# A change to a kernel

A Trainium2 kernel in raw Bass. Each change is traced through the code before it is run; then its result is given, and at the end why.

## The inputs

From the reference program:

~~~python
D_MODEL = 1024
BATCH = 1
SEQ = 128
DEPTH = 1
DEC_BATCH = 1
DEC_SEQ = 512
PAST_LEN = 128
GRID_W = 64
D_MIX = D_MODEL
GLA_HEADS = 4
GLA_WIDTH = D_MIX // 2
GLA_DV = GLA_WIDTH // GLA_HEADS
GLA_DK = GLA_DV // 2
GLA_LOWRANK = 16
GLA_GATE_NORM = 16.0
GLA_CHUNK = 64
SGU_WIDTH = D_MIX - GLA_WIDTH
SGU_GROUPS = 4
SGU_CH = SGU_WIDTH // SGU_GROUPS
SGU_CHUNK = 128
N_EXPERTS = 16
EC_CAPACITY_FACTOR = 2
D_EXPERT = 2048
EPS = 1e-6
QK_W = GLA_HEADS * GLA_DK
OFF_Q = 0
OFF_K = OFF_Q + QK_W
OFF_V = OFF_K + QK_W
OFF_G = OFF_V + GLA_WIDTH
OFF_AF = OFF_G + GLA_WIDTH
OFF_AB = OFF_AF + GLA_LOWRANK
OFF_U = OFF_AB + GLA_LOWRANK
OFF_SV = OFF_U + SGU_WIDTH
D_IN = OFF_SV + SGU_WIDTH
kernel_name = "hybrid_gla_sgu_ecmoe_diffusion_step"
_drawn_inputs = setup_inputs
def setup_inputs(seed: int = 0) -> dict:
    key = jax.random.key(seed)
    ks = jax.random.split(key, 32)
    f32 = jnp.float32
    nrm = lambda i, shape, s: jax.random.normal(ks[i], shape, f32) * s
    st_shape = (DEC_BATCH, DEPTH, GLA_HEADS, GLA_DK, GLA_DV)
    return {
        "x_prompt": nrm(0, (BATCH, SEQ, D_MODEL), 1.0),
        "x_sample": nrm(1, (DEC_BATCH, DEC_SEQ, D_MODEL), 1.0),
        "state_gla_fwd": nrm(2, st_shape, 0.5),
        "state_gla_bwd": nrm(3, st_shape, 0.5),
        "c": nrm(4, (DEC_BATCH, D_MODEL), 1.0),
        "c_ctx": nrm(5, (D_MODEL,), 1.0),
        "ada_w": nrm(6, (DEPTH, D_MODEL, 6 * D_MODEL), 0.5 * D_MODEL ** -0.5),
        "ada_b": nrm(7, (DEPTH, 6 * D_MODEL), 0.02),
        "norm1_w": 1.0 + nrm(8, (DEPTH, D_MODEL), 0.02),
        "w_in": nrm(9, (DEPTH, D_MODEL, D_IN), D_MODEL ** -0.5),
        "gla_wa2_f": nrm(10, (DEPTH, GLA_LOWRANK, QK_W), GLA_LOWRANK ** -0.5),
        "gla_ba_f": nrm(11, (DEPTH, QK_W), 0.1),
        "gla_wa2_b": nrm(12, (DEPTH, GLA_LOWRANK, QK_W), GLA_LOWRANK ** -0.5),
        "gla_ba_b": nrm(13, (DEPTH, QK_W), 0.1),
        "gla_norm_w": 1.0 + nrm(14, (DEPTH, GLA_DV), 0.02),
        "sgu_norm_w": 1.0 + nrm(15, (DEPTH, SGU_WIDTH), 0.02),
        "sgu_ws": nrm(16, (DEPTH, SGU_GROUPS, SGU_CHUNK, SGU_CHUNK), SGU_CHUNK ** -0.5),
        "sgu_bs": 1.0 + nrm(17, (DEPTH, SGU_GROUPS, SGU_CHUNK), 0.02),
        "w_out": nrm(18, (DEPTH, D_MIX, D_MODEL), D_MIX ** -0.5),
        "norm2_w": 1.0 + nrm(19, (DEPTH, D_MODEL), 0.02),
        "router_w": nrm(20, (DEPTH, D_MODEL, N_EXPERTS), D_MODEL ** -0.5),
        "exp_w1": nrm(21, (DEPTH, N_EXPERTS, D_MODEL, D_EXPERT), D_MODEL ** -0.5),
        "exp_w3": nrm(22, (DEPTH, N_EXPERTS, D_MODEL, D_EXPERT), D_MODEL ** -0.5),
        "exp_w2": nrm(23, (DEPTH, N_EXPERTS, D_EXPERT, D_MODEL), D_EXPERT ** -0.5),
        "final_norm_w": 1.0 + nrm(24, (D_MODEL,), 0.02),
    }
def setup_inputs(seed=0):
    import zlib
    import numpy as np
    out = dict(_drawn_inputs(seed))
    spreads = {}
    factors = {'state_gla_fwd': 8.0,
     'state_gla_bwd': 8.0,
     'gla_norm_w': 8.0,
     'sgu_norm_w': 8.0,
     'sgu_bs': 8.0,
     'norm2_w': 8.0,
     'final_norm_w': 2.873}
    for name, (base, spread) in spreads.items():
        noise = np.random.default_rng([zlib.crc32(name.encode()), seed]).standard_normal(out[name].shape)
        drawn = base * np.exp(spread * noise) if base else spread * noise
        out[name] = __import__('jax').numpy.asarray(drawn.astype(out[name].dtype))
    for name, factor in factors.items():
        out[name] = (out[name] * factor).astype(out[name].dtype)
    return out
~~~

## The kernel

This version passes the check below. Parts that the changes do not touch are left out, as marked.

~~~python
from contextlib import ExitStack
import numpy as np
import concourse.bass as bass
from concourse import mybir
ALU = mybir.AluOpType
ACT = mybir.ActivationFunctionType
F32 = mybir.dt.float32
I32 = mybir.dt.int32
U32 = mybir.dt.uint32
AX_X = mybir.AxisListType.X
P = 128
D = 1024
KT = D // P
SAMPLE, PROMPT = 512, 128
TILES = (SAMPLE + PROMPT) // P
ST = SAMPLE // P
TOK = SAMPLE + PROMPT
# ... lines 18 to 23 stand in the diff
GROUPS = 4
EXPERTS = 16
FE = 2048
CAP_S, CAP_P = 2 * SAMPLE // EXPERTS, 2 * PROMPT // EXPERTS
SLOTS = CAP_S + CAP_P
GRID_W = 64
EPS = 1e-6
LAST = EXPERTS - 1
COL_QK, COL_V, COL_G, COL_A, COL_U, COL_SV = 0, 512, 1024, 1536, 1568, 2080
BANKS = 8
ADA_ORDER = list(range(12))
PAIRS = KT // 2
CHUNK_F = 4096
RING = 6
TRUNK_RING = 3
ZERO_PRODUCTS = 2
V_C, V_CCTX, V_ADAB, V_N1, V_BS, V_BA, V_GLAW, V_ROWS = 0, 8, 16, 64, 72, 76, 80, 81
C_ROWS = V_ADAB
# ... lines 42 to 44 left out
def shape_constants():
    j = np.arange(P)[:, None]
    i = np.arange(P)[None, :]
    same = (j // CH) == (i // CH)
# ... lines 49 to 51 left out
    keep = np.broadcast_to((np.arange(TOK) % CH != 0).astype(np.float32), (P, TOK))
    table = np.concatenate([ident, fwd, bwd, keep], axis=1).astype(np.float32)
    nf = D // 4
    omega = (1.0 / (np.float32(10000.0) ** (np.arange(nf, dtype=np.float32) / np.float32(nf)))).astype(np.float32)
    def emb(n):
        a = np.arange(n, dtype=np.float32)[:, None] * omega[None, :]
        return np.concatenate([np.sin(a), np.cos(a)], axis=-1).astype(np.float32)
    token = np.arange(SAMPLE)[None, :]
    row_of = (token // GRID_W == np.arange(SAMPLE // GRID_W)[:, None]).astype(np.float32)
    col_of = (token[:, 0:P] % GRID_W == np.arange(GRID_W)[:, None]).astype(np.float32)
    return table, np.concatenate([emb(SAMPLE // GRID_W), row_of], axis=1), np.concatenate([emb(GRID_W), col_of], axis=1)
FRONT = {("cvec",): 1, ("posC",): 4, ("posR", 0): 5, ("posR", 1): 6, ("posR", 2): 7, ("posR", 3): 0, ("vec",): 1, ("adaF", 0): 1, ("adaG", 0): 6,
         ("xT", 0): 2, ("adaF", 1): 7, ("xT", 1): 3, ("adaG", 1): 6, ("xT", 2): 4, ("xT", 3): 5, ("qkS", 0): 1, ("qkS", 1): 2, ("qkS", 2): 0,
         ("qkS", 3): 3, ("adaR", 1): 6, ("adaT", 1): 7, ("xT", 4): 4, ("xT", 5): 5, ("adaR", 2): 6, ("adaT", 2): 7, ("xTp", 0): 6,
         ("xTp", 1): 7, ("xT", 6): 4, ("xT", 7): 5, ("adaR", 3): 6, ("adaT", 3): 7}
SUMMED = range(4, 10)
PLACED = {("hT", ST - 1, 0): 1, ("hT", ST - 1, 1): 2, ("logit", ST - 2): 7, ("lgT", ST - 1): 4, ("logit", ST - 1): 5, ("mT", ST, 0): 7, ("mT", ST, 1): 3, ("pS",): 2, ("out", ST, 0): 0, ("out", ST, 1): 1,
          ("slotsS",): 7, ("g2",): 6, ("hT", ST, 0): 5, ("hT", ST, 1): 4, ("lgT", ST): 7, ("XS", 0): 2, ("XS", 1): 6, ("logit", ST): 5,
          ("pP",): 5, ("slots",): 5, ("XP",): 6}
# ... lines 71 to 77 stand in the diff
    names += [("u", 0), ("sum", 8)] + [("g1",)] + [("u", t) for t in range(1, TILES)]
    names += [(name, t) for t in range(2) for name in ("attF", "attB")]
    names += [("sv", 0), ("sum", 9), ("sv", 1), ("mix", 0), ("o", 0)] + [(name, t - i) for t in range(2, TILES) for i, name in enumerate(("sv", "mix"))]
    names += [("bias_two",), ("mT", 0, 0), ("mT", 0, 1)]
    for t in range(2, TILES + 1):
        if t < TILES:
            names += [("attF", t), ("attB", t)]
        if t == 2:
            names += [("mix", ST)]
        names += [("o", t - 1)] + ([("logit", t - 4)] if t >= 4 else []) + [("out", t - 2, 0)]
        if t == 2:
            names += [("bias",)]
        if t < TILES:
            names += [("mT", t - 1, 0), ("mT", t - 1, 1)]
        if t >= 3:
            names += [("hT", t - 3, 0), ("hT", t - 3, 1)]
        names += [("out", t - 2, 1)]
        if t >= 3:
            names += [("lgT", t - 3)]
    names += [("hT", ST - 1, 0), ("hT", ST - 1, 1), ("g2",), ("logit", ST - 2), ("lgT", ST - 1), ("logit", ST - 1)]
    names += [("mT", ST, 0), ("mT", ST, 1), ("pS",), ("out", ST, 0), ("slotsS",), ("out", ST, 1)]
    names += [("XS", 0), ("XS", 1), ("hT", ST, 0), ("hT", ST, 1), ("lgT", ST), ("logit", ST)]
# ... lines 100 to 102 left out
        bank = FRONT.get(name, PLACED.get(name))
# ... lines 104 to 108 left out
JOB, TRUNK_IN_BANK = job_numbers()
ROLES = [["R1_0"], ["R3_0"], ["R1_1"], ["R3_1"], ["R1_2"], ["R3_2"], ["Y_A"], ["Y_B"]]
ROLE_BANK = {role: b for b, roles in enumerate(ROLES) for role in roles}
# ... lines 112 to 115 left out
PART = 32
# ... lines 117 to 124 left out
CHUNK_OF = {c: n for n, (c, slot) in enumerate(TRUNK_CHUNKS)}
# ... lines 126 to 129 left out
    before = [i for i in range(n) if CHUNK_SLOT[i] == slot]
# ... lines 131 to 134 left out
def trunk_kernel(nc, x_prompt, x_sample, s0_f, s0_b, c, c_ctx, ada_w, ada_b, norm1_w, w_in, wa2_f, ba_f,
                 wa2_b, ba_b, gla_norm_w, sgu_norm_w, sgu_ws, sgu_bs, w_out, norm2_w, router_w, w1, w3, w2,
                 final_norm_w, table, pos_row, pos_col, y_prompt, y_sample, new_f, new_b):
    with ExitStack() as ctx:
# ... lines 139 to 143 left out
        consts = sb("consts", 3 * P + TOK)
# ... lines 145 to 147 left out
        keep = consts[:, 3 * P:3 * P + TOK]
        logit_parts = consts[:, 3 * P + 512:3 * P + TOK]
        vecs = sb("vecs", 96)
# ... lines 151 to 164 left out
        hT = feat[:].rearrange("p (k n) -> p k n", k=KT)
# ... lines 166 to 170 left out
        chunk_decay = sb("chunk_decay", HEADS * CHUNKS)[:].rearrange("p (h n) -> p h n", h=HEADS)
        up = TRUNK_RING * CHUNK_F
        q = ring[:, up:up + 2560].rearrange("p (h n) -> p h n", h=HEADS)
        k = ring[:, up + 2560:up + 5120].rearrange("p (h n) -> p h n", h=HEADS)
        v = ring[:, up + 5120:up + 7680].rearrange("p (t n) -> p t n", t=TILES)
        g = ring[:, up + 7680:up + 10240].rearrange("p (t n) -> p t n", t=TILES)
        att = ring[:, up + 10240:up + 11264].rearrange("p (b h n) -> p b h n", b=2, h=HEADS)
        twice_diag = ring[:, up + 11264:up + 11392]
        sum_turned = ring[:, up + 11392:up + 11648].rearrange("p (k n) -> p k n", k=KT)
        extra = {"first": ring[:, up + 4096:up + 8192], "second": ring[:, up + 8192:up + 12288]}
        pos_r = ring[0:SAMPLE // GRID_W, up:up + 1024]
        pos_c = ring[0:GRID_W, up + 1024:up + 1024 + 512 + P]
        both = sb("both", 15872)
        z = both[:, 0:2560]
        cum = both[:, 2560:5120]
        rem = both[:, 5120:7680]
        states = both[:, 0:5120].rearrange("p (n h e) -> p n h e", n=CHUNKS, h=HEADS)
        xn = both[:, 0:5120].rearrange("p (t d) -> p t d", t=TILES)
# ... lines 189 to 195 stand in the diff
        o_tok = both[:, 7680:8704].rearrange("p (b n) -> p b n", b=2)
        o_sq = both[:, 8704:9216]
        o_first = both[:, 7168:7680]
        out_tmp = both[:, 9216:10240].rearrange("p (b n) -> p b n", b=2)
        s = both[:, 10240:12800].rearrange("p (t n) -> p t n", t=TILES)
        gate1_sums = both[:, 10752:12800].rearrange("p (w d) -> p w d", w=2)
        ada_sums = both[:, 12800:14848].rearrange("p (b w n) -> p b w n", b=2, w=2)
        mixT = both[:, 12800:14848].rearrange("p (b k n) -> p b k n", b=2, k=KT)
        sgu_sq = both[:, 13824:14336]
        fin = both[:, 14336:14848].rearrange("p (h e) -> p h e", h=HEADS)
        ada_rows = both[:, 12800:13824].rearrange("p (b n) -> p b n", b=2)
        h2T = both[:, 14848:15872].rearrange("p (k n) -> p k n", k=KT)
        zeros = both[:, 14848:15360]
        wsT = both[:, 14848:15360].rearrange("p (g n) -> p g n", g=GROUPS)
        sgu_w = both[:, 15360:15872]
        half_rows = slice(PART, PART + EXPERTS)
        top_work = both[0:PART + EXPERTS, 10240:10496]
# ... lines 213 to 261 left out
        psum = ctx.enter_context(nc.psum_tensor("psum", [P, BANKS, 512], F32))
        xn2_dram = nc.dram_tensor("xn2_dram", [TOK, D], F32, kind="Internal").ap()
        acc_dram = nc.dram_tensor("acc_dram", [TOK, D], F32, kind="Internal").ap()
# ... lines 265 to 381 left out
        def bank(n):
            return psum[:, n % BANKS, :]
        def wait_filled(eng, n):
            eng.wait_ge(psum_filled[n % BANKS], n // BANKS + 1)
        def wait_stored(eng, n):
            eng.wait_ge(psum_stored[n % BANKS], n // BANKS + 1)
        def wait_bank_free(pe, n):
            if n >= BANKS:
                wait_stored(pe, n - BANKS)
        def filled(ins, n):
            ins.then_inc(psum_filled[n % BANKS], 1)
        def stored(ins, n):
            ins.then_inc(psum_stored[n % BANKS], 1)
# ... lines 395 to 451 left out
        vec_sources = [(V_C, c.rearrange("a (k n) -> (a k) n", n=P)), (V_CCTX, c_ctx.rearrange("(k n) -> k n", n=P)),
                       (V_ADAB, ada_b.rearrange("a (k n) -> (a k) n", n=P)), (V_N1, norm1_w.rearrange("a (k n) -> (a k) n", n=P)),
                       (V_BS, sgu_bs[0]), (V_GLAW, gla_norm_w),
                       (V_BA, ba_f.rearrange("a (h n) -> (a h) n", n=DK))]
        block = ctx.enter_context(nc.Block())
        @block.sync
        def _(sp):
# ... lines 459 to 464 left out
            for c, (piece, loaded) in enumerate(first_pieces):
                if c == 0:
                    for kt, owns in enumerate(((ada_first_loaded, ada_first_loaded), (ada_second_loaded, loaded))):
                        for half, own in enumerate(owns):
                            sp.dma_start(piece.rearrange("p (k s n) -> p k s n", k=KT, s=2)[:, :, half, P * kt:P * (kt + 1)],
                                         ada_k[:, :, D * half + P * kt:D * half + P * (kt + 1)]).then_inc(own, 16)
                for half, own in enumerate((ada_shift_loaded[c], loaded) if c > 0 else ()):
# ... lines 472 to 487 left out
            for n, ((name, col), slot) in enumerate(TRUNK_CHUNKS):
# ... lines 489 to 494 left out
                if n == 5:
                    sp.dma_start(consts[:, P:], table[:, P:3 * P + TOK]).then_inc(consts_loaded, 16)
# ... lines 497 to 529 left out
            for i, t in enumerate(OUT_ORDER):
# ... lines 531 to 538 left out
        def _(pool):
            nc.gpsimd.memset(zeros, 0.0).then_inc(zeros_ready, 1)
            nc.gpsimd.memset(silu_c, 0.0).then_inc(silu_c_zeroed, 1)
            nc.gpsimd.memset(a_up, 0.0).then_inc(wa_zeroed, 1)
            pool.wait_ge(wa_zeroed, 1)
            pool.wait_ge(mod_ready, PAIRS)
            for gr in range(4):
                lo = gr * PART
                pool.dma_start(a_up[lo:lo + LOWRANK, :, 0:DK], wa2_f[0].rearrange("r (h n) -> r h n", n=DK)).then_inc(wa_loaded, 16)
                pool.dma_start(a_up[lo + LOWRANK:lo + 2 * LOWRANK, :, DK:P], wa2_b[0].rearrange("r (h n) -> r h n", n=DK))\
                    .then_inc(wa_loaded, 16)
            pool.dma_start(w_a, in_k[:, :, COL_A:COL_A + 2 * LOWRANK]).then_inc(wa_loaded, 16)
            pool.dma_start(router, router_w[0].rearrange("(p k) e -> p k e", k=KT)).then_inc(router_loaded, 16)
            for i, src in enumerate((norm2_w[0], ada_b[0, 128 * SHIFT2:128 * SHIFT2 + D], ada_b[0, 128 * SCALE2:128 * SCALE2 + D])):
                pool.dma_start(vecs2[:, i, :], src.rearrange("(p k) -> p k", k=KT)).then_inc(vecs2_loaded, 16)
            pool.dma_start(sgu_w, sgu_norm_w.to_broadcast([P, 512])).then_inc(sguw_loaded, 16)
# ... lines 555 to 563 left out
            def double_diagonal(t):
                wait_stored(pool, JOB["attF", t])
                wait_stored(pool, JOB["attB", t])
                nc.gpsimd.tensor_tensor(att[:, t % 2, :, :], att[:, t % 2, :, :], twice_diag[:, None, :].to_broadcast([P, HEADS, P]), ALU.mult)\
# ... lines 568 to 578 left out
            def clear_gate2(half):
# ... lines 580 to 582 left out
                lo = 128 * GATE2 + 512 * half
                for w in range(2):
                    pool.dma_start(gate2_sums(half, w)[0:1, :], ada_b[:, lo:lo + 512]).then_inc(gate2_bias_loaded[half], 16)
# ... lines 586 to 599 left out
            cols = [slice(half * 512, (half + 1) * 512) for half in range(2)]
# ... lines 601 to 608 left out
            pool.indirect_dma_start(out=xe_rows[0:CAP_S, :], out_offset=None, in_=xn2_dram[0:SAMPLE, :],
# ... lines 610 to 614 left out
            pool.dma_start(final_w, final_norm_w.rearrange("(a n) -> a n", a=1).to_broadcast([P, D])).then_inc(final_loaded, 16)
# ... lines 616 to 620 left out
            for half in range(2):
                pool.dma_start(final_half[half * CAP_S:(half + 1) * CAP_S, :],
                               final_norm_w[512 * half:512 * (half + 1)].rearrange("(a n) -> a n", a=1).to_broadcast([CAP_S, 512]))\
# ... lines 624 to 652 left out
        def _(pe):
            def ada_product(c5, steps=range(2)):
# ... lines 655 to 659 left out
                for i in steps:
                    for gr in range(4):
                        kt = 4 * i + gr
                        mm = nc.tensor.matmul(bank(n)[gr * PART:(gr + 1) * PART, :], silu_c[:, kt, :], w[:, kt, :],
                                              start=(i == 0), stop=(i == 1))
                if i == 1:
                    filled(mm, n)
            def ada_first_product(half):
# ... lines 668 to 674 left out
                for i in range(2):
                    for gr in range(4):
                        kt = 4 * i + gr
                        mm = nc.tensor.matmul(bank(n)[gr * PART:(gr + 1) * PART, 0:2 * P], silu_c[:, kt, :], w[:, kt, :, half * P:(half + 1) * P],
                                              start=(i == 0), stop=(i == 1))
                filled(mm, n)
            def ada_first_turn(half):
# ... lines 682 to 687 left out
                filled(mm, n)
            def ada_turn(c5):
# ... lines 690 to 694 left out
                filled(mm, n)
            def sum_rows(c5):
# ... lines 697 to 699 left out
                for gr in range(4):
                    w, half = (0 if gr // 2 == c5 % 2 else 1), gr % 2
                    mm = nc.tensor.matmul(bank(n)[gr * PART:(gr + 1) * PART, 0:256], ones.to_broadcast([P, PART]),
                                          ada_sums_of(c5)[:, w, half * 256:(half + 1) * 256], start=True, stop=True)
                filled(mm, n)
            def project(name, col, tiles=range(TILES)):
                w = wait_trunk_chunk(pe, CHUNK_OF["in", col])
                for t in tiles:
                    n = JOB[name, t]
                    wait_bank_free(pe, n)
                    for kt in range(KT):
                        mm = nc.tensor.matmul(bank(n), hT[:, kt, t * P:(t + 1) * P], w[:, kt, :],
                                              start=(kt == 0), stop=(kt == KT - 1))
                    filled(mm, n)
# ... lines 714 to 721 left out
            filled(nc.tensor.transpose(bank(n)[:, 0:C_ROWS], vec_rows[0:C_ROWS, :], ident[0:C_ROWS, 0:C_ROWS]), n)
            pe.wait_ge(pos_loaded, 32)
            n = JOB["posC",]
            filled(nc.tensor.matmul(bank(n), pos_c[:, 512:512 + P], pos_c[:, 0:512], start=True, stop=True), n)
            for t in range(ST):
                n = JOB["posR", t]
                filled(nc.tensor.matmul(bank(n), pos_r[:, 512 + P * t:512 + P * (t + 1)], pos_r[:, 0:512], start=True, stop=True), n)
            def turn_x(kt):
# ... lines 730 to 733 left out
                filled(mm, n)
            def turn_x_prompt(half):
# ... lines 736 to 740 left out
                filled(mm, n)
            w = chunk(CHUNK_SLOT[CHUNK_OF["in", COL_QK]]).rearrange("p (k n) -> p k n", k=KT)
            def qk_sample(m, kt):
                if kt == 0:
                    wait_bank_free(pe, JOB["qkS", m])
                return nc.tensor.matmul(bank(JOB["qkS", m]), w[:, kt, m * P:(m + 1) * P], hT[:, kt, 0:SAMPLE],
# ... lines 747 to 750 left out
            filled(nc.tensor.transpose(bank(n)[:, 0:V_ROWS], vec_rows[0:V_ROWS, :], ident[0:V_ROWS, 0:V_ROWS]), n)
# ... lines 752 to 778 left out
            for m in range(4):
                for kt in (6, 7):
                    wait_stored(pe, JOB["xT", kt])
                    mm = qk_sample(m, kt)
                filled(mm, JOB["qkS", m])
            pe.wait_ge(hp_dve, 2)
            pe.wait_ge(hp_act, 2)
            n = JOB["qkP",]
            wait_bank_free(pe, n)
            for m in range(4):
                for kt in range(KT):
                    mm = nc.tensor.matmul(bank(n)[:, m * P:(m + 1) * P], w[:, kt, m * P:(m + 1) * P], hT[:, kt, SAMPLE:TOK],
                                          start=(kt == 0), stop=(kt == KT - 1))
            filled(mm, n)
            pe.wait_ge(ws_loaded, 16)
            n = JOB["wsT",]
            wait_bank_free(pe, n)
            for gr in range(GROUPS):
# ... lines 797 to 822 stand in the diff
            sum_rows(6)
            pe.wait_ge(kdT_ready, 1)
            kdT = rem.rearrange("p (h n) -> p h n", h=HEADS)
            for t in range(TILES):
                if t == 2:
                    sum_rows(7)
                n = JOB["kd", t]
                wait_bank_free(pe, n)
                for hd in range(HEADS):
                    mm = nc.tensor.transpose(bank(n)[:, hd * P:(hd + 1) * P], kdT[:, hd, t * P:(t + 1) * P], ident)
                filled(mm, n)
            for t in range(TILES):
                jobs = (JOB["ds", 2 * t], JOB["ds", 2 * t + 1])
                wait_stored(pe, JOB["v", t])
                wait_stored(pe, JOB["kd", t])
                for n in jobs:
                    wait_bank_free(pe, n)
                for hd in range(HEADS):
                    for half, n in enumerate(jobs):
                        rows = slice(half * CH, (half + 1) * CH)
                        mm = nc.tensor.matmul(bank(n)[:, hd * P:(hd + 1) * P], kd[rows, t, hd, :],
                                              v[rows, t, hd * P:(hd + 1) * P], start=True, stop=True)
                        if hd == HEADS - 1:
                            filled(mm, n)
            def gate2_products():
# ... lines 848 to 850 left out
                for half in range(2):
                    for w in range(2):
                        at = PART * (2 * half + w)
                        mm = nc.tensor.matmul(bank(n)[at:at + PART, :], ones.to_broadcast([P, PART]), gate2_sums(half, w), start=True, stop=True)
                filled(mm, n)
            def attention(t):
# ... lines 857 to 859 left out
                for hd in range(HEADS):
                    for d, n in enumerate(jobs):
                        mm = nc.tensor.matmul(bank(n)[:, hd * P:(hd + 1) * P], k[d * DK:(d + 1) * DK, hd, t * P:(t + 1) * P],
                                              q[d * DK:(d + 1) * DK, hd, t * P:(t + 1) * P], start=True, stop=True)
                        if hd == HEADS - 1:
                            filled(mm, n)
            def gla_out(t):
# ... lines 867 to 869 left out
                for hd in range(HEADS):
                    o = bank(n)[:, hd * P:(hd + 1) * P]
                    vh = v[:, t, hd * P:(hd + 1) * P]
                    nc.tensor.matmul(o, att[:, t % 2, hd, :], vh, start=(hd == 0), stop=False, skip_group_check=True)
                for hd in range(HEADS):
                    o = bank(n)[:, hd * P:(hd + 1) * P]
                    for half in range(2):
                        ck = 2 * t + half
                        mm = nc.tensor.matmul(o[half * CH:(half + 1) * CH, :], q[:, hd, ck * CH:(ck + 1) * CH],
                                              states[:, ck, hd, :], start=False, stop=True, skip_group_check=True)
                filled(mm, n)
            def mix_channels(t):
# ... lines 882 to 884 left out
                for gr in range(GROUPS):
                    mm = nc.tensor.matmul(bank(n)[:, gr * P:(gr + 1) * P], wsT[:, gr, :],
                                          s_vn(t)[:, gr * P:(gr + 1) * P], start=True, stop=True)
                filled(mm, n)
            def gate1_products():
# ... lines 890 to 892 left out
                for w in range(2):
                    for half in range(2):
                        at = PART * (2 * w + half)
                        mm = nc.tensor.matmul(bank(n)[at:at + PART, :], ones.to_broadcast([P, PART]), gate1_sums[:, w, half * 512:(half + 1) * 512],
                                              start=True, stop=True)
                filled(mm, n)
# ... lines 899 to 920 left out
            def mix_turn(t):
                pe.wait_ge(o_ready, t + 1)
                pe.wait_ge(s_ready, t + 1)
                for half in range(2):
# ... lines 925 to 929 left out
                    filled(mm, n)
            def mix_out(t, half, behind=None):
# ... lines 932 to 940 left out
                filled(mm, n)
            def by_row(rows):
                return rows.rearrange("p (m k) -> p k m", k=KT)
            def route_turn(t):
                pe.wait_ge(x1_ready, t + 1)
                for half in range(2):
                    n = JOB["hT", t, half]
# ... lines 948 to 951 left out
                    filled(mm, n)
            def route_parts(t):
                n = JOB["lgT", t]
                wait_bank_free(pe, n)
                wait_stored(pe, JOB["hT", t, 0])
                wait_stored(pe, JOB["hT", t, 1])
                for i in range(2):
                    for gr in range(4):
                        kt = 4 * i + gr
                        mm = nc.tensor.matmul(bank(n)[gr * PART:(gr + 1) * PART, 0:P], router_amp[:, kt].rearrange("p w e -> p (w e)"), h2T[:, kt, :],
                                              start=(i == 0), stop=(i == 1))
                filled(mm, n)
            def route_sum(t):
# ... lines 965 to 968 left out
                filled(nc.tensor.matmul(bank(n)[:, 0:EXPERTS], logit_parts, group_sum[:, w * EXPERTS:(w + 1) * EXPERTS], start=True, stop=True), n)
            def route_bias_sums():
# ... lines 971 to 974 left out
                filled(mm, n)
            def route_bias():
# ... lines 977 to 979 left out
                for w in range(2):
                    mm = nc.tensor.matmul(bank(n)[:, w * EXPERTS:(w + 1) * EXPERTS], ident[0:2, w:w + 1].to_broadcast([2, P]), bias_two,
                                          start=True, stop=True)
                filled(mm, n)
# ... lines 984 to 1014 left out
            spare_products("hT", (ST, 0), 1)
# ... lines 1016 to 1021 left out
            filled(mm, n)
            def sample_slots():
# ... lines 1024 to 1026 left out
                filled(nc.tensor.transpose(bank(n)[:, 0:EXPERTS], top_rows[:, 0, :], ident[0:EXPERTS, 0:EXPERTS]), n)
# ... lines 1028 to 1031 left out
            for half in range(2):
# ... lines 1033 to 1038 left out
                filled(mm, n)
# ... lines 1040 to 1042 left out
            def prompt_probs():
# ... lines 1044 to 1046 left out
                filled(nc.tensor.transpose(bank(n)[0:EXPERTS, 0:P], probs[:, ST, 0:EXPERTS], ident), n)
            def all_slots():
# ... lines 1049 to 1053 left out
                filled(mm, n)
            def prompt_rows():
# ... lines 1056 to 1061 left out
                filled(mm, n)
# ... lines 1063 to 1159 left out
        def _(act):
# ... lines 1161 to 1168 left out
            act.dma_start(vec_rows[V_BA:V_BA + HEADS, DK:P], ba_b.rearrange("a (h n) -> (a h) n", n=DK)).then_inc(vecs_loaded, 16)
# ... lines 1170 to 1181 left out
            nc.scalar.activation(silu_c[:, :, 0:2], vecs[:, V_C:V_C + 16].rearrange("p (w k) -> p k w", w=2), ACT.Silu)\
# ... lines 1183 to 1196 left out
            for c in range(PAIRS):
# ... lines 1198 to 1205 left out
                stored(nc.scalar.activation(hT[:, kt, 0:SAMPLE], bank(n), ACT.Identity, bias=mod[:, shift1(kt), 0:1],
# ... lines 1207 to 1215 left out
                if c == 2:
                    n = JOB["xTp", 0]
                    wait_filled(act, n)
                    stored(nc.scalar.copy(hT[:, 0:4, SAMPLE:TOK], bank(n).rearrange("p (k n) -> p k n", k=4)), n)
            for half in range(2):
                wait_stored(act, JOB["xTp", half])
                for kt in (4 * half, 4 * half + 2):
                    ins = nc.scalar.activation(hT[:, kt, SAMPLE:TOK], hT[:, kt, SAMPLE:TOK], ACT.Identity, bias=mod[:, shift1(kt), 1:2],
                                               scale=amp1[:, kt, 1:2])
                ins.then_inc(hp_act, 1)
            for m in range(5):
                n = JOB["qkS", m] if m < 4 else JOB["qkP",]
                wait_filled(act, n)
                for mm in ([m] if m < 4 else range(4)):
                    dst, scale = (q, DK ** -0.5) if mm < 2 else (k, 1.0)
                    for hh in range(2):
                        for half in range(2):
                            src = bank(n)[hh * DK:(hh + 1) * DK, :] if m < 4 else bank(n)[hh * DK:(hh + 1) * DK, mm * P:(mm + 1) * P]
                            hd = 2 * (mm % 2) + hh
                            lo, hi = (0, SAMPLE) if m < 4 else (SAMPLE, TOK)
                            ins = nc.scalar.activation(dst[half * DK:(half + 1) * DK, hd, lo:hi], src, ACT.Copy, scale=scale)
# ... lines 1237 to 1240 left out
            wait_stored(act, JOB["zP",])
# ... lines 1242 to 1256 left out
            nc.scalar.activation(chunk_decay, stats[:, 40:80].rearrange("p (h n) -> p h n", h=HEADS), ACT.Exp,
# ... lines 1258 to 1262 left out
            for t in range(TILES):
                n = JOB["kd", t]
                wait_filled(act, n)
                stored(nc.scalar.copy(kd[:, t, :, :], bank(n).rearrange("p (h n) -> p h n", h=HEADS)), n)
            act.wait_ge(qe_ready, 1)
            act.wait_ge(ke_ready, 1)
            for ck in range(CHUNKS):
                n = JOB["ds", ck]
                wait_filled(act, n)
                src = bank(n).rearrange("p (h e) -> p h e", h=HEADS)
                if ck < SCH:
                    moves = [(slice(0, DK), ck + 1)] * (ck + 1 < SCH) + [(slice(DK, P), ck - 1)] * (ck > 0)
                    dsts = [(rows, states[rows, to, :, :]) for rows, to in moves]
                elif ck == SCH:
                    dsts = [(slice(0, DK), states[0:DK, SCH + 1, :, :]), (slice(DK, P), fin[DK:P, :, :])]
                else:
                    dsts = [(slice(0, DK), fin[0:DK, :, :]), (slice(DK, P), states[DK:P, SCH, :, :])]
                for rows, dst in dsts:
                    ins = nc.scalar.copy(dst, src[rows])
# ... lines 1282 to 1295 left out
            def mix_store(t):
# ... lines 1297 to 1303 left out
                stored(nc.scalar.activation(mixT[:, t % 2, 0:4, :], bank(n).rearrange("p (k n) -> p k n", k=4), ACT.Identity,
                                            bias=0.0, scale=vecs[:, V_GLAW:V_GLAW + 1]), n)
# ... lines 1306 to 1324 left out
            def h2_store(t):
                n = JOB["hT", t, 0]
# ... lines 1327 to 1358 left out
            for half in range(2):
                own = slice(2 * half * PART, (2 * half + 1) * PART)
                for to in (2 * half, 2 * half + 1):
                    nc.scalar.copy(gate2_s[PART * to:PART * (to + 1)], bank(n)[own])
                own = slice((2 * half + 1) * PART, (2 * half + 2) * PART)
# ... lines 1364 to 1397 left out
            for i, t in enumerate(OUT_ORDER):
# ... lines 1399 to 1411 left out
        def _(dve):
# ... lines 1413 to 1422 left out
            stored(nc.vector.tensor_copy(vecs[:, 0:C_ROWS], bank(n)[:, 0:C_ROWS]), n)
# ... lines 1424 to 1432 left out
            stored(nc.vector.tensor_copy(vecs[:, C_ROWS:V_ROWS], bank(n)[:, C_ROWS:V_ROWS]), n)
# ... lines 1434 to 1442 left out
            def sum_ada(c5):
# ... lines 1444 to 1446 left out
                rows = chunk(slot).rearrange("p (k n) -> p k n", k=KT)
# ... lines 1448 to 1454 left out
                for kt in range(KT):
                    for w in range(2):
# ... lines 1457 to 1460 left out
                        if kt == 0 and c5 >= 6:
                            ins = nc.vector.tensor_scalar(sums[:, w, :], rows[:, kt, :], scale, None, ALU.mult)
                        else:
                            ins = nc.vector.scalar_tensor_tensor(sums[:, w, :], rows[:, kt, :], scale, sums[:, w, :], ALU.mult, ALU.add)
                        ins.then_inc(ada_step, 1)
            def store_sum(c5):
                base, i = (SHIFT2, 1) if c5 < 8 else (SCALE2, 2)
                own, other = (slice(64 * half, 64 * half + 64) for half in (c5 % 2, 1 - c5 % 2))
# ... lines 1469 to 1479 left out
            ada_bias = vecs[:, V_ADAB:V_ADAB + 2 * KT].rearrange("p (s k) -> p s k", s=2)
            for half in range(2):
# ... lines 1482 to 1487 left out
                nc.vector.tensor_tensor(two, two, ada_bias[:, :, half, None].to_broadcast([P, 2, 2]), ALU.add)\
                    .then_inc(mod_summed if half else mod_first_summed, 1)
                dve.wait_ge(mod_summed if half else mod_first_summed, 1)
                nc.vector.scalar_tensor_tensor(amp1[:, half, :], two[:, 1, :], 1.0, vecs[:, V_N1 + half:V_N1 + half + 1].to_broadcast([P, 2]),
# ... lines 1492 to 1495 left out
            stored(nc.vector.tensor_scalar(hT[:, 1, 0:SAMPLE], bank(n), amp1[:, 1, 0:1], mod[:, shift1(1), 0:1], ALU.mult, ALU.add), n)
            for c in range(1, PAIRS):
# ... lines 1498 to 1504 left out
                nc.vector.tensor_tensor(four, four, ada_bias[:, :, 2 * c:2 * c + 2, None].to_broadcast([P, 2, 2, 2]), ALU.add)\
                    .then_inc(mod_summed, 1)
                dve.wait_ge(mod_summed, c + 1)
                ks = slice(2 * c, 2 * c + 2)
                nc.vector.scalar_tensor_tensor(amp1[:, ks, :], four[:, 1], 1.0, vecs[:, V_N1 + 2 * c:V_N1 + 2 * c + 2, None].to_broadcast([P, 2, 2]),
                                               ALU.add, ALU.mult).then_inc(mod_ready, 1)
                dve.wait_ge(mod_ready, c + 1)
                kt = 2 * c + 1
                n = JOB["xT", kt]
                wait_filled(dve, n)
                stored(nc.vector.tensor_scalar(hT[:, kt, 0:SAMPLE], bank(n), amp1[:, kt, 0:1], mod[:, shift1(kt), 0:1], ALU.mult, ALU.add), n)
                if c == 1:
                    dve.wait_ge(x_squared, TILES)
                    mean_recip(stats[:, 9:10], stats[:, 4:5], D, x_recip)
                    dve.wait_ge(x_rs, 2)
                    nc.vector.tensor_scalar(xn[:, ST, :], x[:, ST, :], stats[:, 14:15], None, ALU.mult).then_inc(xn_prompt_ready, 1)
                if c == 2:
                    n = JOB["xTp", 1]
                    wait_filled(dve, n)
                    stored(nc.vector.tensor_copy(hT[:, 4:8, SAMPLE:TOK], bank(n).rearrange("p (k n) -> p k n", k=4)), n)
            for half in range(2):
                wait_stored(dve, JOB["xTp", half])
                for kt in (4 * half + 1, 4 * half + 3):
# ... lines 1528 to 1537 stand in the diff
                n = JOB["zS", hd]
                wait_filled(dve, n)
                stored(nc.vector.tensor_scalar(z3[:, hd, 0:SAMPLE], bank(n), vecs[:, V_BA + hd:V_BA + hd + 1], None, ALU.add), n)
            n = JOB["zP",]
            wait_filled(dve, n)
            for hd in range(HEADS):
                ins = nc.vector.tensor_scalar(z3[:, hd, SAMPLE:TOK], bank(n)[:, hd * P:(hd + 1) * P],
                                              vecs[:, V_BA + hd:V_BA + hd + 1], None, ALU.add)
            stored(ins, n)
            nc.vector.memset(ones, 1.0).then_inc(ones_ready, 1)
            sum_ada(4)
            dve.wait_ge(consts_loaded, 16)
            dve.wait_ge(z_ln, 1)
            link(nc.vector.scalar_tensor_tensor(z, z, 0.0, rem, ALU.min, ALU.subtract))
            for hd in range(HEADS):
                ins = nc.vector.tensor_tensor_scan(cum3[:, hd, :], keep, z3[:, hd, :], 0.0, ALU.mult, ALU.add)
            link(ins)
            cum4 = cum.rearrange("p (m n) -> p m n", n=CH)
            z4 = z.rearrange("p (m n) -> p m n", n=CH)
            rem4 = rem.rearrange("p (m n) -> p m n", n=CH)
            total = stats[:, 40:80]
            link(nc.vector.tensor_copy(total, cum4[:, :, CH - 1]))
            tot_b = stats[:, 40:80, None].to_broadcast([P, HEADS * CHUNKS, CH])
            link(nc.vector.tensor_tensor(cum4[DK:P], tot_b[DK:P], cum4[DK:P], ALU.subtract))
            nc.vector.tensor_tensor(cum4[DK:P], cum4[DK:P], z4[DK:P], ALU.add).then_inc(cum_ready, 1)
            dve.wait_ge(cum_ready, 1)
            nc.vector.tensor_tensor(rem4, tot_b, cum4, ALU.subtract).then_inc(rem_ready, 1)
            q2 = q.rearrange("p h n -> p (h n)")
            k2 = k.rearrange("p h n -> p (h n)")
            wait_stored(dve, JOB["qkP",])
# ... lines 1568 to 1589 left out
            def advance(rows, dst, src, ck):
                for hd in range(HEADS):
                    ins = nc.vector.scalar_tensor_tensor(dst[rows, hd, :], src[rows, hd, :], chunk_decay[rows, hd, ck:ck + 1],
                                                         dst[rows, hd, :], ALU.mult, ALU.add)
                return ins
            lower, upper = slice(0, DK), slice(DK, P)
# ... lines 1596 to 1600 left out
            def mask(t):
                for name, m in (("attF", mask_f), ("attB", mask_b)):
# ... lines 1603 to 1608 left out
                    stored(nc.vector.copy_predicated(att[:, t % 2, :, :], m[:, None, :].to_broadcast([P, HEADS, P]),
                                                     bank(n).rearrange("p (h n) -> p h n", h=HEADS)), n)
            def head_norm(t):
# ... lines 1612 to 1614 left out
                link(nc.vector.tensor_reduce(stats[:, 104:108], squares.rearrange("p (g n) -> p g n", g=HEADS), AX_X, ALU.add))
                mean_recip(stats[:, 104:108], stats[:, 104:108], DV, o_recip)
                dve.wait_ge(o_rs, t + 1)
                o3 = ot.rearrange("p (g n) -> p g n", g=HEADS)
                link(nc.vector.tensor_tensor(o3, o3, stats[:, 108:112, None].to_broadcast([P, HEADS, P]), ALU.mult))
# ... lines 1620 to 1624 left out
            def mix_store(t):
# ... lines 1626 to 1629 left out
                for gr in range(GROUPS):
                    cols = slice(gr * P, (gr + 1) * P)
                    ins = nc.vector.scalar_tensor_tensor(s[:, t, cols], sgu_sq[:, cols], vecs[:, V_BS + gr:V_BS + gr + 1],
# ... lines 1633 to 1635 left out
            def second_amps():
                link(nc.vector.scalar_tensor_tensor(amp2, mod[:, SCALE2:SCALE2 + KT, :], 1.0,
                                                    vecs2[:, 0, :, None].to_broadcast([P, KT, 2]), ALU.add, ALU.mult))
                dve.wait_ge(router_loaded, 16)
                for w in range(2):
                    ins = nc.vector.tensor_tensor(router_amp[:, :, w, :], router, amp2[:, :, w:w + 1].to_broadcast([P, KT, EXPERTS]), ALU.mult)
                ins.then_inc(router_amp_ready, 1)
            dve.wait_ge(sguw_loaded, 16)
            for t in range(TILES):
# ... lines 1645 to 1651 left out
                nc.vector.tensor_tensor(sv3, sv3, stats[:, 84:88, None].to_broadcast([P, GROUPS, P]), ALU.mult)\
# ... lines 1653 to 1655 left out
                if t == 1:
# ... lines 1657 to 1661 left out
                    nc.vector.tensor_tensor(fold.rearrange("p (a n) -> p a n", a=2), ident[:, None, 0:CAP_S].to_broadcast([P, 2, CAP_S]),
                                            ident[:, None, CAP_S:P].to_broadcast([P, 2, CAP_S]), ALU.add).then_inc(fold_ready, 1)
            def residual(t, half):
                w = 0 if t < ST else 1
                n = JOB["out", t, half]
                cols = slice(half * 512, (half + 1) * 512)
# ... lines 1668 to 1677 left out
            def store_route(t):
                n = JOB["hT", t, 1]
# ... lines 1680 to 1695 left out
            def sum_gate2(half, first, end):
# ... lines 1697 to 1701 left out
                rows = chunk(slot).rearrange("p (k n) -> p k n", k=KT)
                for kt in range(first, end):
                    for w in range(2):
# ... lines 1705 to 1707 left out
                        nc.vector.scalar_tensor_tensor(gate2_sums(half, w), rows[:, kt, :], silu_c[:, kt, w:w + 1], gate2_sums(half, w),
# ... lines 1709 to 1742 left out
            def softmax(lo, hi):
                n = hi - lo
                part = logits[:, lo:hi]
                top = stats[:, 112 + lo:112 + hi]
                link(nc.vector.tensor_reduce(top, part, AX_X, ALU.max))
                nc.vector.tensor_tensor(part, part, top[:, :, None].to_broadcast([P, n, EXPERTS]), ALU.subtract).then_inc(max_ready, 1)
                dve.wait_ge(exp_ready, 1 if lo == 0 else 2)
                total = stats[:, 120 + lo:120 + hi]
                link(nc.vector.tensor_reduce(total, part, AX_X, ALU.add))
                link(nc.vector.reciprocal(total, total))
                nc.vector.tensor_tensor(probs[:, lo:hi, 0:EXPERTS], part, total[:, :, None].to_broadcast([P, n, EXPERTS]), ALU.mult)\
                    .then_inc(probs_ready, 1)
            def top_round(work, r, name=None, last=False):
                eight = slice(8 * r, 8 * r + 8)
                rows = slice(0, work.shape[0])
                values = work if name is None else bank(JOB[name,])[rows, 0:work.shape[1]]
                if name is not None:
                    wait_filled(dve, JOB[name,])
                link(nc.vector.max(top_val[rows, eight], values))
                ins = nc.vector.max_index(top_at[rows, eight], top_val[rows, eight], values)
# ... lines 1763 to 1765 left out
                ins = nc.vector.match_replace(out=work, in_to_replace=top_val[rows, eight], in_values=values, imm_value=-1.0)
# ... lines 1767 to 1784 left out
            nc.vector.tensor_scalar(top_rows[:, 0, 0:CAP_S], top_at[half_rows, CAP_S - 1::-1], float(SAMPLE // 2), None, ALU.add)
# ... lines 1786 to 1794 left out
            xe_parts = ((slice(0, CAP_S), 0), (slice(CAP_S, SLOTS), 1))
            def modulate(src, half, own, parts=xe_parts):
                kt = slice(4 * half, 4 * half + 4)
                first, end = parts[0][0].start, parts[-1][0].stop
                src = src[:, 0:4 * (end - first)].rearrange("p (k n) -> p k n", k=4)
                for slots, w in parts:
                    shape = [P, 4, slots.stop - slots.start]
                    ins = nc.vector.tensor_tensor(xe[:, kt, slots], src[:, :, slots.start - first:slots.stop - first],
                                                  amp2[:, kt, w:w + 1].to_broadcast(shape), ALU.mult)
                own(ins)
                for slots, w in parts:
                    shape = [P, 4, slots.stop - slots.start]
                    ins = nc.vector.tensor_tensor(xe[:, kt, slots], xe[:, kt, slots],
                                                  mod[:, SHIFT2 + 4 * half:SHIFT2 + 4 * half + 4, w:w + 1].to_broadcast(shape), ALU.add)
# ... lines 1809 to 1822 left out
            for i in (0, 4):
                to = CAP_S if i == 0 else 0
                ins = nc.vector.tensor_scalar(top_rows[:, i, to:to + CAP_P], top_at[0:EXPERTS, CAP_S:SLOTS], float(SAMPLE), None, ALU.add)
# ... lines 1826 to 1828 left out
            for part in range(PARTS - 1):
                nc.vector.scalar_tensor_tensor(top_rows[:, 5 + part, :].rearrange("p (a n) -> p a n", a=4),
                                               top_rows[:, 0, None, part * PART:(part + 1) * PART].to_broadcast(shape), 4.0, quarter_at.to_broadcast(shape),
                                               ALU.mult, ALU.add)
            shape = [EXPERTS, 2, CAP_S]
            nc.vector.scalar_tensor_tensor(top_rows[:, 8, :].rearrange("p (a n) -> p a n", a=2), top_rows[:, 0, None, 0:CAP_S].to_broadcast(shape),
                                           2.0, quarter_at[:, 0:2, 0:1].to_broadcast(shape), ALU.mult, ALU.add)
            shape = [EXPERTS, 4, CAP_P]
            for twice in range(2):
                at = slice(twice * CAP_P, (twice + 1) * CAP_P)
                nc.vector.scalar_tensor_tensor(top_rows[:, 7, :].rearrange("p (a n) -> p a n", a=4)[:, :, at],
                                               top_rows[:, 0, None, CAP_S:SLOTS].to_broadcast(shape), 4.0, quarter_at.to_broadcast(shape),
# ... lines 1841 to 1857 left out
            slots = slice(CAP_S, SLOTS)
            link(nc.vector.tensor_tensor(xe[:, :, slots], src, amp2[:, :, 1:2].to_broadcast([P, KT, CAP_P]), ALU.mult))
            stored(nc.vector.tensor_tensor(xe[:, :, slots], xe[:, :, slots],
                                           mod[:, SHIFT2:SHIFT2 + KT, 1:2].to_broadcast([P, KT, CAP_P]), ALU.add), n)
# ... lines 1862 to 1866 left out
            def scale_tiles():
# ... lines 1868 to 1871 left out
                for i, t in enumerate(OUT_ORDER):
# ... lines 1873 to 1894 left out
            def expert_work(expert, last=False):
# ... lines 1896 to 1913 left out
                else:
# ... lines 1915 to 1919 left out
                    kinds = ((slice(0, CAP_S), 0), (slice(CAP_S, PADDED), 1))
                    for slots, w in kinds:
                        shape = [P, KT, slots.stop - slots.start]
                        ins = nc.vector.tensor_tensor(xe[:, :, slots], xe[:, :, slots], amp2[:, :, w:w + 1].to_broadcast(shape), ALU.mult)
                    link_expert(ins)
                    for slots, w in kinds:
                        shape = [P, KT, slots.stop - slots.start]
                        ins = nc.vector.tensor_tensor(xe[:, :, slots], xe[:, :, slots], mod[:, SHIFT2:SHIFT2 + KT, w:w + 1].to_broadcast(shape),
# ... lines 1928 to 1932 left out
                for odd in range(2):
                    rows = slice(2 * PART * odd, 2 * PART * (odd + 1))
                    ins = nc.vector.scalar_tensor_tensor(y_pair[:, odd, :], y_b[rows], prob_now[rows, 1:2], gate2_p[rows], ALU.mult, ALU.mult)
                role_stored(ins, "Y_B")
                wait_role_stored(dve, "Y_B", expert)
                for half in range(2):
                    rows, cols = slice(PART * half, PART * (half + 1)), slice(512 * half, 512 * (half + 1))
                    dst = last_y_p if last else y[CAP_S:PADDED]
                    ins = nc.vector.tensor_tensor(dst[:, cols], y_pair[rows, 0, :], y_pair[rows, 1, :], ALU.add)
# ... lines 1942 to 1947 left out
                for half in range(2):
                    rows, cols = slice(CAP_S * half, CAP_S * (half + 1)), slice(512 * half, 512 * (half + 1))
                    ins = nc.vector.scalar_tensor_tensor(y[0:CAP_S, cols], y_a[rows], prob_now[rows, 0:1], gate2_s[rows], ALU.mult, ALU.mult)
# ... lines 1951 to 1960 left out
_OUTS = [(1, PROMPT, D), (1, SAMPLE, D), (1, 1, HEADS, DK, DV), (1, 1, HEADS, DK, DV)]
def kernel(**inputs):
# ... lines 1963 to 1973 left out
    for i, shape in enumerate(_OUTS):
# ... lines 1975 to 1978 left out
~~~

## The check

Each version is built for the chip and then run in the instruction-level simulator with its race detector on. The run must end, and the outputs must be finite and agree with the reference within bounds. A version can fail by a data race, a semaphore race, a deadlock, NaN or inf, wrong values, a read of memory that it has not written, or a refusal by the build. The simulator fills memory that was never written with NaN and refuses most reads of bytes that still belong to an earlier tile.

## Change 1, to the kernel above

~~~diff
--- before.py
+++ after.py
@@ -18,6 +18,7 @@
 HEADS, DK, DV = 4, 64, 128
 CH = 64
 CHUNKS = TOK // CH
+BLOCK = TOK // 4
 SCH = SAMPLE // CH
 LOWRANK = 16
 GATE_NORM = 16.0
@@ -71,7 +72,7 @@
 def job_numbers():
     names = list(FRONT)
     names += [("qkP",), ("wsT",)]
-    names += [("aS",), ("aP",)] + [("zS", h) for h in range(HEADS)] + [("zP",)]
+    names += [("a",)] + [("zS", h) for h in range(HEADS)] + [("zP",)]
     names += [("v", t) for t in range(TILES)]
     names += [("g", t) for t in range(TILES)] + [("sum", 6)]
     names += [("kd", 0), ("kd", 1), ("sum", 7)] + [("kd", t) for t in range(2, TILES)] + [("ds", n) for n in range(CHUNKS)]
@@ -189,7 +190,7 @@
         gate1_rows = both[:, 5120:7168].rearrange("p (w d) -> p w d", w=2)
         kd = both[:, 7680:10240].rearrange("p (t h d) -> p t h d", t=TILES, h=HEADS)
         a_up = both[:, 7680:8192].rearrange("p (h n) -> p h n", h=HEADS)
-        aT = both[:, 8192:8832]
+        aT = both[:, 8192:8192 + BLOCK]
         w_a = both[:, 8832:9088].rearrange("p (k n) -> p k n", k=KT)
         vec_rows = both[:, 9088:9216]
         ws = both[:, 9216:9728].rearrange("p (g n) -> p g n", g=GROUPS)
@@ -797,26 +798,29 @@
                 mm = nc.tensor.transpose(bank(n)[:, gr * P:(gr + 1) * P], ws[:, gr, :], ident)
             filled(mm, n)
             pe.wait_ge(wa_loaded, 16 * 9)
-            for name, lo, hi in (("aS", 0, SAMPLE), ("aP", SAMPLE, TOK)):
-                n = JOB[name,]
-                wait_bank_free(pe, n)
-                for i in range(2):
-                    for gr in range(4):
-                        kt = 4 * i + gr
-                        mm = nc.tensor.matmul(bank(n)[gr * PART:(gr + 1) * PART, 0:hi - lo], w_a[:, kt, :], hT[:, kt, lo:hi],
-                                              start=(i == 0), stop=(i == 1))
-                filled(mm, n)
-            wait_stored(pe, JOB["aS",])
-            wait_stored(pe, JOB["aP",])
+            n = JOB["a",]
+            wait_bank_free(pe, n)
+            for kt in range(KT):
+                for gr in range(4):
+                    mm = nc.tensor.matmul(bank(n)[gr * PART:(gr + 1) * PART, 0:BLOCK], w_a[:, kt, :], hT[:, kt, gr * BLOCK:(gr + 1) * BLOCK],
+                                          start=(kt == 0), stop=(kt == KT - 1))
+            filled(mm, n)
+            wait_stored(pe, JOB["a",])
+            for n in [JOB["zS", hd] for hd in range(HEADS)] + [JOB["zP",]]:
+                wait_bank_free(pe, n)
+            for step in range(HEADS):
+                for gr in range(4):
+                    hd = (step + gr) % HEADS
+                    rows = slice(gr * PART, (gr + 1) * PART)
+                    lo, hi = gr * BLOCK, min((gr + 1) * BLOCK, SAMPLE)
+                    mm = nc.tensor.matmul(bank(JOB["zS", hd])[:, lo:hi], a_up[rows, hd, :], aT[rows, 0:hi - lo], start=True, stop=True)
+                    if step == HEADS - 1:
+                        filled(mm, JOB["zS", hd])
             for hd in range(HEADS):
-                n = JOB["zS", hd]
-                wait_bank_free(pe, n)
-                filled(nc.tensor.matmul(bank(n), a_up[:, hd, :], aT[:, 0:SAMPLE], start=True, stop=True), n)
-            n = JOB["zP",]
-            wait_bank_free(pe, n)
-            for hd in range(HEADS):
-                mm = nc.tensor.matmul(bank(n)[:, hd * P:(hd + 1) * P], a_up[:, hd, :], aT[:, SAMPLE:TOK], start=True, stop=True)
-            filled(mm, n)
+                rows = slice(3 * PART, P)
+                mm = nc.tensor.matmul(bank(JOB["zP",])[:, hd * P:(hd + 1) * P], a_up[rows, hd, :], aT[rows, SAMPLE - 3 * BLOCK:BLOCK],
+                                      start=True, stop=True)
+            filled(mm, JOB["zP",])
             project("v", COL_V)
             project("g", COL_G)
             pe.wait_ge(ones_ready, 1)
@@ -1528,10 +1532,9 @@
                     ins = nc.vector.tensor_scalar(hT[:, kt, SAMPLE:TOK], hT[:, kt, SAMPLE:TOK], amp1[:, kt, 1:2], mod[:, shift1(kt), 1:2],
                                                   ALU.mult, ALU.add)
                 ins.then_inc(hp_dve, 1)
-            for name, lo, hi in (("aS", 0, SAMPLE), ("aP", SAMPLE, TOK)):
-                n = JOB[name,]
-                wait_filled(dve, n)
-                stored(nc.vector.tensor_copy(aT[:, lo:hi], bank(n)[:, 0:hi - lo]), n)
+            n = JOB["a",]
+            wait_filled(dve, n)
+            stored(nc.vector.tensor_copy(aT, bank(n)[:, 0:BLOCK]), n)
             z3 = z.rearrange("p (h n) -> p h n", h=HEADS)
             cum3 = cum.rearrange("p (h n) -> p h n", h=HEADS)
             for hd in range(HEADS):
~~~

### Trace

1. Hunks in order.
 - `BLOCK = TOK // 4` adds a constant, 160.
 - `names += [("a",)]` replaces two job names with one, so later jobs may get other numbers and banks.
 - `aT` shrinks from columns 8192:8832 to 8192:8352 of `both`.
 - The PE hunk makes one "a" product, four banks of `zS` filled in rotation from 32-row slices, and `zP` from rows 96:128.
 - The DVE hunk makes one copy of [128, 160] into `aT`, in place of two.

2. Is the new "a" product the right quantity? For each `kt` in 0..7 and `gr` in 0..3, `w_a[:, kt, :]` (K=128, M=32) meets `hT[:, kt, gr * BLOCK:(gr + 1) * BLOCK]`, into partitions 32gr..32gr+31, columns 0:160.
 - First trips: kt=0, gr=0 reads tokens 0:160; gr=1 reads 160:320.
 - Last trip: kt=7, gr=3 reads tokens 480:640.
 - Group gr therefore holds all eight K tiles of its own 160 tokens. Before, group gr held the partial sum over kt = gr and 4+gr for all tokens, and the K=128 product with `a_up` added the groups. The meaning changed, so the consumer must change too.

3. Can interleaved accumulation groups in one bank spoil each other? `start=(kt == 0)` is issued four times into one bank, once per quadrant. The Trainium skill's PSUM page states that first_mm clears bits over the bank times the quadrants written, and that groups in different quadrants are independent. M=32 at 0, 32, 64, 96 touches one quadrant each. Each quadrant's first matmul starts its group and its eighth stops it. All four use 128 rows, so they differ by column tile only. The output is 160 fp32, 640 bytes, inside one bank. This is sound.

4. Are all columns of `hT` written before "a"? Block 3 mixes sample tokens 480:512 with prompt tokens 512:640. The sample part was needed by `qk_sample`, which for kt 6 and 7 has `wait_stored(pe, JOB["xT", kt])`; the lower kt waits lie in omitted lines, but qkS reads the same columns earlier on the same queue. The prompt part is covered by `pe.wait_ge(hp_dve, 2)` and `pe.wait_ge(hp_act, 2)`, before `qkP`. `w_a` and `a_up` are covered by `pe.wait_ge(wa_loaded, 16 * 9)`: eight DMAs in the gr loop and one for `w_a`, nine in all.

5. The copy: `wait_filled(dve, n)`, then `tensor_copy(aT, bank(n)[:, 0:BLOCK])`, shapes [128,160] on both sides. All 128 partitions were written by the four groups. PE then waits `wait_stored(pe, JOB["a",])`, so no `aT` read precedes the copy. The removed waits on "aS" and "aP" go with their removed increments on both sides; no printed line still names them.

6. Does the consumer match? `a_up` is loaded per group: rows lo..lo+15 get `wa2_f` into columns 0:DK, rows lo+16..lo+31 get `wa2_b` into DK:P, the remainder zeroed by memset. Each 32-row slice is therefore a full copy of the weights. `a_up[rows, hd, :]` with `aT[rows, 0:hi - lo]` is a K=32 product giving z for block gr.
 - gr=0: columns 0:160; gr=1: 160:320; gr=2: 320:480; gr=3: lo=480, hi=min(640,512)=512, 32 columns from `aT[96:128, 0:32]`.
 - The union is 0:512 without gap or overlap, so the DVE read of `bank(n)` in full finds no unwritten column.
 - `zP` reads `aT[96:128, 32:160]`, since 512-480=32: tokens 512:640, 128 columns per head, four heads, 512 in all.

7. Are the operands legal? Both operands start at partitions 0, 32, 64 or 96, the same for each pair, and the outputs start at 0 with M=128. The TensorE page allows row positions of 0/32/64/96, taken from where the operands start.

8. Is each `filled` on the last write to its bank? By hand, `hd = (step + gr) % 4`:
 - step 0: gr 0,1,2,3 → hd 0,1,2,3
 - step 1: 1,2,3,0
 - step 2: 2,3,0,1
 - step 3: 3,0,1,2
 Each bank gets each gr once, and its fourth write is in step 3, where the increment sits. One increment per job, as `wait_filled` expects. MATMULs start and complete in program order by the TensorE page, so that increment covers the three earlier writes. DVE waits for hd=0 first, filled second in step 3; nothing circular. DVE may read bank 0 while PE writes hd 1, 2 and `zP`, which are other jobs' banks.

9. Does `start=True` on each of four writes to one bank erase the earlier columns? It clears bits, not data, and nothing later accumulates on those columns. The values stay.

10. Row tiles sharing a bank. Within a step four row tiles hit four different banks. Across steps, bank 1 is written by gr=1 in step 0 and by gr=0 in step 1, three matmuls later; no wait stands between them. The PSUM page warns that different row tiles must not write one bank at the same time. Could these overlap? Step 1's gr=0 must follow step 0's gr=0 on the same row strip, and step 0's gr=1 started just after that one, so a short overlap on silicon is not excluded by the printed code; in-order starts and completions do not forbid it. It is the one place where an ordering rests on spacing alone. The rotation keeps adjacent instructions apart. The result is a possible conflict, not a certain one, and it needs a checker that models concurrent row tiles. `zP` itself stays on row tile 96.

11. Could holding four `zS` banks plus `zP` before filling any deadlock? The waits are on the occupants eight job numbers earlier. If two of these five shared a bank, `wait_bank_free` would wait for a store that needs an unfilled `zS`. The bank rule is in omitted lines; the names are consecutive and none is in `FRONT` or `PLACED`, so rotation over eight banks would keep them distinct. Earlier occupants (qkS and adaT kinds) are stored by their engines before those wait on z. The one-job shift moves later default jobs together; neighbours of `FRONT` and `PLACED` entries change. Whether a placed job then waits on a later store cannot be read from the printed lines.

12. Is the space freed from `aT` reused wrongly? Columns 8352:8832 are simply unused until `kd` covers 7680:10240. ACT writes `kd` after `wait_filled(act, JOB["kd", t])`, issued on PE after the z products, which by then have completed.

13. Weighing: values, coverage, increments and waits all agree. The riskiest new access is the rotating write of bank hd by different row tiles, eased by `hd = (step + gr) % HEADS` and in-order completion but not fully closed. Second is the shifted bank numbering. Neither is a certain fault. The forecast is a pass, with a bank conflict as the main alternative.

Verdict before the run: it passes the check (chance of passing: 75 in 100).

### Result

The version failed with a data race.

~~~text
PsumBankConflict: PSUM bank conflict (core 0): PE WRITE(psum) and the earlier PE WRITE(psum) both use PSUM bank 0, partitions 0-31, and nothing orders them: the earlier instruction is PE instruction #209 and engine PE is only synchronized with PE instructions through #207. PSUM collision: two Tensor Engine matmuls from different row tiles (stationary operands at SBUF partitions 32 and 0, tiling mode 32x128) write the same PSUM bank quadrant (partitions 0-127 and 0-127) without ordering. The PE array runs different row tiles of one tiling mode concurrently; on trn2 this is NRT error 1004 (PSUM_COLLISION) at 4 or more fp32 columns per matmul and silently wrong sums at 1-2 columns.
Prior Instruction I-884 :  PE Matmult out=[dt.float32@psum_set+160:[[4096, 128], [1, 160]]] in=[dt.float32@both_set+516096:[[15872, 32], [1, 160]], dt.float32@both_set+515712:[[15872, 32], [1, 128]]] start_tensor_calc=True stop_tensor_calc=True tile_size=(32, 128) tile_position=(32, 0) 
Current Instruction I-887 :  PE Matmult out=[dt.float32@psum_set:[[4096, 128], [1, 160]]] in=[dt.float32@both_set+8192:[[15872, 32], [1, 160]], dt.float32@both_set+7808:[[15872, 32], [1, 128]]] start_tensor_calc=True stop_tensor_calc=True tile_size=(32, 128) tile_position=(0, 0) 
~~~

## Trying a fix

Step 10 found this: I-884 is step 0, gr=1, columns from 160; I-887 is step 1, gr=0, columns from 0. Both have hd=1, bank 0. PE #209 needs ordering, but coverage ends at #207. A completion wait between steps closes every such reuse and keeps the rotation.

~~~diff
--- before.py
+++ after.py
@@ -262,4 +262,5 @@
             return ada_sums[:, 1 if c5 == 7 else 0, :, :]
         psum = ctx.enter_context(nc.psum_tensor("psum", [P, BANKS, 512], F32))
+        z_step_done = ctx.enter_context(nc.semaphore())
         xn2_dram = nc.dram_tensor("xn2_dram", [TOK, D], F32, kind="Internal").ap()
         acc_dram = nc.dram_tensor("acc_dram", [TOK, D], F32, kind="Internal").ap()
@@ -810,4 +811,6 @@
                 wait_bank_free(pe, n)
             for step in range(HEADS):
+                if step > 0:
+                    pe.wait_ge(z_step_done, step)
                 for gr in range(4):
                     hd = (step + gr) % HEADS
@@ -817,4 +820,6 @@
                     if step == HEADS - 1:
                         filled(mm, JOB["zS", hd])
+                if step < HEADS - 1:
+                    mm.then_inc(z_step_done, 1)
             for hd in range(HEADS):
                 rows = slice(3 * PART, P)
~~~

The fourth matmul of steps 0, 1 and 2 raises `z_step_done` to 1, 2 and 3. The next step waits for that count, so in-order completion covers all four row tiles before a bank changes tile. Those matmuls carry no `filled` increment. `zP` stays on one row tile in its own bank. The new risks are one more semaphore and a fault from the shifted job numbers in omitted lines that the race hid. A pass is likelier than not. Chance of passing: 77 in 100.

The patched version passed the check.

The run confirms that the three `z_step_done` waits are enough for the check and that the shifted job numbers bring no second fault there; the patched version was not run on a chip. The patch cures the fault and keeps the whole change. It gives up overlap between steps, though not within one. The forecast's "in its own bank" for `zP` rests on the left-out bank rule. The printed lines show no other place to mend.

## Why change 1 failed

The deciding rule is in the message and in the Trainium skill's PSUM page: different row tiles must not write one bank at once, and software must order them. Disjoint columns do not help.

The earlier kernel was protected by full-height products with `a_up[:, hd, :]`, which split no bank between row tiles.

A chip is exposed to the same hazard; this exact timing was not run there.

The trace in hindsight. Step 10 found that "no wait stands between them" and then discounted it: "a possible conflict, not a certain one, and it needs a checker that models concurrent row tiles". It let spacing stand in for ordering, although the check is a race check and the cited page says that software must synchronise different row tiles. The missing wait already decided the case.

Step 13 repeated the error with "eased by `hd = (step + gr) % HEADS` and in-order completion". Its "values, coverage, increments and waits all agree" was also false for the waits, since one was missing. Ordered starts and ends still let two matmuls overlap, and the TensorE page shows different row tiles starting about 4 ns apart. In-order completion serves an increment that something waits on: `filled` in step 8, and `z_step_done` in the patched version.

Step 10's "bank 1" is zS1; physically it is bank 0. Step 11 left the numbering open, and the patched version passed with that numbering unchanged.

To carry over. When a full-height product is split into row tiles, list the row tile of every matmul that writes each PSUM bank. Two different row tiles of one tiling mode in one bank × quadrant need a synchronising wait or an explicit drain between them; disjoint columns, rotation and issue order do not replace it.
